# A change to a kernel

A Trainium2 kernel in Tile for eight cores. Each change is traced through the code before it is run; then its result is given, and at the end why.

## The inputs

From the reference program:

~~~python
D_MODEL = 1024
BATCH = 1
SEQ = 1024
DEPTH = 1
MLSTM_HEADS = 4
MLSTM_HEAD_DIM = D_MODEL // MLSTM_HEADS
MLSTM_WIDTH = MLSTM_HEADS * MLSTM_HEAD_DIM
MLSTM_CONV = 4
MLSTM_CHUNK = 128
ATTN_GROUPS = ((128, 1), (512, 4), (2048, 16))
ATTN_HEADS_PER_GROUP = 8
ATTN_HEAD_DIM = 64
ATTN_N_GROUPS = len(ATTN_GROUPS)
ATTN_HEADS = ATTN_N_GROUPS * ATTN_HEADS_PER_GROUP
ATTN_WIDTH = ATTN_HEADS * ATTN_HEAD_DIM
ATTN_OUT = ATTN_HEADS_PER_GROUP * ATTN_HEAD_DIM
ATTN_BLOCK = 128
N_BUCKETS = 32
MAX_DISTANCE = 2048
D_FF = -(-8 * D_MODEL // (3 * 256)) * 256
EPS = 1e-6
IN_SIZES = (MLSTM_WIDTH, MLSTM_WIDTH, MLSTM_WIDTH, 2 * MLSTM_HEADS, MLSTM_WIDTH,
            ATTN_WIDTH, ATTN_WIDTH, ATTN_WIDTH, 2 * D_MODEL)
IN_WIDTH = sum(IN_SIZES)
kernel_name = "hybrid_mlstm_dilated_swa_gated"
_drawn_inputs = setup_float32
def setup_float32(seed: int = 0) -> dict:
    key = jax.random.key(0)
    ks = jax.random.split(key, 20)
    nrm = lambda k, shape, scale: jax.random.normal(k, shape, jnp.float32) * scale
    x = jax.random.normal(ks[0], (BATCH, SEQ, D_MODEL), jnp.float32)
    norm_mix_g = 1.0 + nrm(ks[1], (DEPTH, D_MODEL), 0.02)
    w_in = nrm(ks[2], (DEPTH, D_MODEL, IN_WIDTH), D_MODEL ** -0.5)
    ig_bias = nrm(ks[3], (DEPTH, MLSTM_HEADS), 0.1)
    fg_bias = jnp.linspace(3.0, 6.0, MLSTM_HEADS, dtype=jnp.float32)[None] + nrm(ks[4], (DEPTH, MLSTM_HEADS), 0.1)
    b_gate_if = jnp.concatenate([ig_bias, fg_bias], axis=-1)
    conv_w = nrm(ks[5], (DEPTH, MLSTM_CONV, 2 * MLSTM_WIDTH), MLSTM_CONV ** -0.5)
    conv_b = nrm(ks[6], (DEPTH, 2 * MLSTM_WIDTH), 0.02)
    mlstm_norm_g = 1.0 + nrm(ks[7], (DEPTH, MLSTM_WIDTH), 0.02)
    w_proj_a = nrm(ks[8], (DEPTH, MLSTM_WIDTH, D_MODEL), MLSTM_WIDTH ** -0.5)
    w_proj_b = nrm(ks[9], (DEPTH, ATTN_OUT, D_MODEL), ATTN_OUT ** -0.5)
    w_out = nrm(ks[10], (DEPTH, D_MODEL, D_MODEL), D_MODEL ** -0.5)
    norm_ffn_g = 1.0 + nrm(ks[11], (DEPTH, D_MODEL), 0.02)
    w_gate = nrm(ks[12], (DEPTH, D_MODEL, D_FF), D_MODEL ** -0.5)
    w_up = nrm(ks[13], (DEPTH, D_MODEL, D_FF), D_MODEL ** -0.5)
    w_down = nrm(ks[14], (DEPTH, D_FF, D_MODEL), D_FF ** -0.5)
    rel_bias = nrm(ks[15], (N_BUCKETS, ATTN_HEADS), 0.5)
    norm_final_g = 1.0 + nrm(ks[16], (D_MODEL,), 0.02)
    return {"x": x, "norm_mix_g": norm_mix_g, "w_in": w_in, "b_gate_if": b_gate_if,
            "conv_w": conv_w, "conv_b": conv_b, "mlstm_norm_g": mlstm_norm_g,
            "w_proj_a": w_proj_a, "w_proj_b": w_proj_b, "w_out": w_out,
            "norm_ffn_g": norm_ffn_g, "w_gate": w_gate, "w_up": w_up, "w_down": w_down,
            "rel_bias": rel_bias, "norm_final_g": norm_final_g}
def setup_float32(seed=0):
    import zlib
    import numpy as np
    out = dict(_drawn_inputs(seed))
    spreads = {}
    factors = {'norm_mix_g': 4.859,
     'conv_b': 64.0,
     'mlstm_norm_g': 22.676,
     'norm_ffn_g': 10.653,
     'norm_final_g': 23.332}
    for name, (base, spread) in spreads.items():
        noise = np.random.default_rng([zlib.crc32(name.encode()), seed]).standard_normal(out[name].shape)
        drawn = base * np.exp(spread * noise) if base else spread * noise
        out[name] = __import__('jax').numpy.asarray(drawn.astype(out[name].dtype))
    for name, factor in factors.items():
        out[name] = (out[name] * factor).astype(out[name].dtype)
    return out
def setup_inputs():
    return {k: jnp.asarray(v).astype(jnp.bfloat16) for k, v in setup_float32(0).items()}
~~~

## The kernel

This version passes the check below. Parts that the changes do not touch are left out, as marked.

~~~python
import contextlib
import math
import ml_dtypes
import numpy as np
import concourse.bass as bass
import concourse.tile as tile
from concourse import mybir
from concourse.replica_groups import get_cc_xor_peer_info, get_hbm_peer
BF = mybir.dt.bfloat16
F32 = mybir.dt.float32
ALU = mybir.AluOpType
ACTF = mybir.ActivationFunctionType
AX = mybir.AxisListType
S = 1024
D = 1024
KT = 8
EPS = 1e-6
NEG = -30000.0
C_V = 2048
C_IF = 3072
C_O = 3080
C_QA = 4104
C_KA = 5640
C_VA = 7176
C_G = 8712
DFF = 2816
NFF = DFF // 128
GROUPS = [list(range(8))]
def input_shard_spec():
    return {}
def _bucket(n):
    n = np.asarray(n)
    nf = np.maximum(n, 1).astype(np.float32)
    large = 16 + (np.log(nf / np.float32(16)) / np.float32(math.log(2048 / 16)) * np.float32(16)).astype(np.int32)
    large = np.minimum(large, 31)
    return np.where(n < 16, n, large)
# ... lines 37 to 49 left out
def kernel(tc: tile.TileContext, ins: dict, outs: list) -> None:
    with tc.manual_schedule():
        _kernel(tc, ins, outs)
def _kernel(tc, ins, outs):
# ... lines 54 to 66 left out
    scr_f = nc.dram_tensor("scr_f", [128, 1152], BF)
    scr_v = nc.dram_tensor("scr_v", [1024, 128], BF)
# ... lines 69 to 72 left out
    def kx(ap):
        return ap.rearrange("(k p) c -> p k c", p=128)
    issued = []
    def wdma(out, in_, depth=3):
        i = nc.sync.dma_start(out=out, in_=in_)
        if len(issued) >= depth:
            tc.add_manual_dep(
                i.ins, issued[-depth].ins.name,
                mybir.DependencyInfo(mybir.DependencyClass.Sync, mybir.DependencyReason.DATA), reason="bounded queue",
            )
        issued.append(i)
    def wload(dst, src, kt, step=2, depth=3):
        for k0 in range(0, kt, step):
            k1 = min(k0 + step, kt)
            wdma(dst[:, k0:k1, :], kx(src[k0 * 128 : k1 * 128, :]), depth)
    with contextlib.ExitStack() as es:
# ... lines 89 to 91 left out
        def psg(shape, dt=F32, name="g"):
            return ps.tile(shape, dt, tag="g", bufs=5, name=name)
        idb = cpool.tile([128, 128], BF, name="idb")
        idf = cpool.tile([128, 128], F32, name="idf")
        ones128 = cpool.tile([128, 128], F32, name="ones128")
        onb = cpool.tile([128, 128], BF, name="onb")
        nhalf = cpool.tile([128, 4], F32, name="nhalf")
        cols = cpool.tile([128, 16], F32, name="cols")
        xoT = cpool.tile([128, KT, 128], BF, name="xoT")
        rG = cpool.tile([128, 2, 8, 128], BF, name="rG")
        rA = cpool.tile([128, 8, 2, 128], BF, name="rA")
        ryb = cpool.tile([64, 8, 128], BF, name="ryb")
        wb = cpool.tile([128, 4, D], BF, name="wb")
        p1 = es.enter_context(contextlib.ExitStack())
        a1 = p1.enter_context(tc.sbuf_pool(name="a1", bufs=1))
        aX = es.enter_context(tc.sbuf_pool(name="aX", bufs=1, side="right"))
        qx = aX.tile([128, 8320], BF, tag="x", name="qx")
# ... lines 109 to 112 left out
        xts = [a0.tile([128, D], BF, name=f"xt{t}") for t in range(8)]
        gr = a0.tile([16, 128], BF, name="gr")
        cpr = a0.tile([5, 384], BF, name="cpr")
        tabr = a0.tile([32, 3, 8], BF, name="tabr")
        sel = a0.tile([33, 1152], BF, name="sel")
        wA = wpool.tile([128, KT, 768], BF, tag="w", name="wA")
        wB = wpool.tile([128, KT, 834], BF, tag="w", name="wB")
        wk, watt, wq = wA[:, :, 0:128], wA[:, :, 128:512], wA[:, :, 512:768]
        wv, wva, wo, wg = wB[:, :, 0:130], wB[:, :, 130:322], wB[:, :, 322:578], wB[:, :, 578:834]
        wif = aH.tile([128, KT, 8], BF, name="wif")
        own_s = pid_s * 128
        oth_s = (pid_s // 2) * 256 + 128 - (pid_s % 2) * 128
        nc.vector.memset(onb[:], 1.0)
        nc.vector.memset(ones128[:], 1.0)
        nc.sync.dma_start(out=idb[:], in_=c_idb[:])
        dmy = cpool.tile([128, 4], F32, name="dmy")
        nc.scalar.dma_start(out=gr[0:8, :], in_=ins["norm_mix_g"][0].rearrange("(k p) -> k p", p=128))
        nc.scalar.dma_start(out=gr[8:16, :], in_=ins["norm_ffn_g"][0].rearrange("(k p) -> k p", p=128))
        for t in range(8):
            nc.sync.dma_start(out=xts[t][:], in_=x[t * 128 : (t + 1) * 128, :])
            if t == 0:
                nc.scalar.activation(dmy[:], ones128[:, 0:4], ACTF.Square)
            if t == 3:
                nc.scalar.dma_start(out=idf[:], in_=c_f32[:, 0:128])
        att_cols = ((C_KA, 0), (C_KA, 1), (C_QA, 0), (C_QA, 1), (C_QA, 2), (C_KA, 2))
        for j in (0, 1, 4, 5, 2, 3):
            base, g = att_cols[j]
            wdma(watt[:, :, 64 * j : 64 * j + 64], kx(w_in[:, bass.ds(pid_s * 64 + (base + 512 * g), 64)]))
        wdma(wk, kx(w_in[:, bass.ds(own_s + 1024, 128)]))
        nc.sync.dma_start(out=wif[:], in_=kx(w_in[:, C_IF : C_IF + 8]))
        for i, o in enumerate((own_s + 1024, own_s, oth_s)):
            nc.sync.dma_start(out=cpr[0:4, 128 * i : 128 * i + 128], in_=ins["conv_w"][0][:, bass.ds(o, 128)])
            nc.sync.dma_start(out=cpr[4:5, 128 * i : 128 * i + 128], in_=ins["conv_b"][:, bass.ds(o, 128)])
        wdma(wv[:, :, 0:128], kx(w_in[:, bass.ds(own_s + C_V, 128)]))
        nc.gpsimd.dma_start(out=tabr[:], in_=ins["rel_bias"][:, :].rearrange("b (g h) -> b g h", g=3))
        nc.gpsimd.dma_start(out=sel[:], in_=c_sel[:])
        hT = aH.tile([128, KT, S + 4], BF, name="hT")
        rb = aH.tile([128, S + 4], F32, name="rb")
        kraw = a1.tile([128, S + 4], BF, tag="kx", name="kraw")
        k_own = a1.tile([128, S], BF, name="k_own")
        k_oth = a1.tile([128, S], BF, name="k_oth")
        v_own = a1.tile([128, 8, 129], BF, name="v_own")
        v_oth = a1.tile([128, 8, 129], BF, name="v_oth")
        va = aH.tile([128, 8, 256], BF, name="va")
        va12 = aH.tile([128, 2, 8, 128], BF, name="va12")
        msgA = a1.tile([128, 8, 2, 128], BF, name="msgA")
        nc.gpsimd.memset(nhalf[:], -0.5)
        nc.gpsimd.memset(hT[:, :, 0:4], 0.0)
        nc.gpsimd.memset(rb[:, 0:4], 0.0)
        nc.gpsimd.memset(kraw[:, 0:4], 0.0)
        bias2 = aH.tile([128, 64, 2], BF, name="bias2")
        nc.gpsimd.memset(bias2[:], NEG)
        nc.gpsimd.memset(v_own[:, :, 128:129], 1.0)
        cc1 = p1.enter_context(
            tc.collective(
                replica_groups=GROUPS, shared_outs=[rG[:], rA[:], ryb[:], k_oth[:], v_oth[:]], sems=6
            )
        )
        nc.gpsimd.memset(va[:, :, 192:256], 1.0)
        nc.gpsimd.memset(msgA[:], 0.0)
        nc.gpsimd.memset(va12[:, :, :, 64:128], 1.0)
        warm = psg([128, 128], name="warm")
        for i in range(32):
            nc.tensor.matmul(warm[:], lhsT=onb[:], rhs=onb[:], start=True, stop=True)
        pgr = psg([128, 16], BF, name="pgr")
        nc.tensor.transpose(pgr[:], gr[:], idb[0:16, 0:16])
        nc.vector.tensor_copy(cols[:], pgr[:])
        ss = a1.tile([128, 8], F32, name="ss")
        rT = a1.tile([128, 8], F32, name="rT")
        def hts(k, a, n):
            return hT[:, k, 4 + a : 4 + a + n]
        def xsquare(t):
            junk = a0.tile([128, D], BF, tag="junk", bufs=1, name="junk")
            nc.scalar.activation(junk[:], xts[t][:], ACTF.Square, accum_out=ss[:, t : t + 1])
        def xquarter(qd):
            for h in range(2):
                pt = psg([128, 4, 256], BF, name="pt")
                for u in range(2):
                    for kk in range(4):
                        k = 4 * h + kk
                        nc.tensor.transpose(
                            pt[:, kk, u * 128 : (u + 1) * 128], xts[2 * qd + u][:, k * 128 : (k + 1) * 128], idb[:]
                        )
                nc.vector.tensor_tensor(
                    hT[:, 4 * h : 4 * h + 4, 4 + qd * 256 : 4 + (qd + 1) * 256], pt[:],
                    cols[:, 4 * h : 4 * h + 4].unsqueeze(2).to_broadcast([128, 4, 256]), ALU.mult,
                )
        def token_scale(n):
            s4 = slice(4 * n, 4 * n + 4)
            nc.gpsimd.tensor_scalar(rT[:, s4], ss[:, s4], 1.0 / D, EPS, ALU.mult, ALU.add)
            nc.gpsimd.tensor_tensor(rT[:, s4], rT[:, s4], nhalf[:], ALU.pow)
        def token_bcast(n):
            prb = psg([128, 512], name="prb")
            for t in range(4):
                nc.tensor.matmul(
                    prb[:, t * 128 : (t + 1) * 128], lhsT=rT[:, 4 * n + t : 4 * n + t + 1].to_broadcast([128, 128]),
                    rhs=idf[:], start=True, stop=True,
                )
            nc.scalar.copy(rb[:, 4 + 512 * n : 4 + 512 * n + 512], prb[:])
        def rbs(n):
            return rb[:, 4 + 512 * n : 516 + 512 * n]
        def kmm(n):
            pp = psg([128, 512], name="pk")
            for k in range(KT):
                nc.tensor.matmul(
                    pp[:], lhsT=wk[:, k, :], rhs=hts(k, n * 512, 512), start=(k == 0), stop=(k == KT - 1)
                )
            return pp
        def kevac(n, pp):
            nc.vector.tensor_tensor(kraw[:, 4 + n * 512 : 4 + (n + 1) * 512], pp[:], rbs(n), ALU.mult)
        def kproj(n):
            kevac(n, kmm(n))
        qA, k01 = qx[:, 4224:5248], qx[:, 5248:6272]
        qC, k2 = qx[0:64, 6272:7296], qx[0:64, 7296:8320]
        def attproj(j, n):
            sl = slice(n * 512, (n + 1) * 512)
            pp = psg([128, 512], name="patt")
            for k in range(KT):
                nc.tensor.matmul(
                    pp[:], lhsT=watt[:, k, j * 128 : (j + 1) * 128], rhs=hts(k, n * 512, 512),
                    start=(k == 0), stop=(k == KT - 1),
                )
            return pp
        def attevac(j, n, pp):
            sl = slice(n * 512, (n + 1) * 512)
            r_ = rbs(n)
            if j == 0:
                nc.vector.tensor_tensor(k01[:, sl], pp[:], r_, ALU.mult)
            elif j == 1:
                nc.vector.scalar_tensor_tensor(qA[:, sl], pp[:], 0.125, r_, ALU.mult, ALU.mult)
            else:
                nc.vector.scalar_tensor_tensor(qC[:, sl], pp[0:64, :], 0.125, r_[0:64, :], ALU.mult, ALU.mult)
                nc.vector.tensor_tensor(
                    k2.rearrange("p (b a i) -> p i b a", b=8, a=2)[:, n * 32 : (n + 1) * 32, :, :],
                    pp[64:128, :].rearrange("p (i b a) -> p i b a", b=8, a=2),
                    r_[64:128, :].rearrange("p (i b a) -> p i b a", b=8, a=2), ALU.mult,
                )
# ... lines 250 to 252 left out
        taba = a1.tile([33, 3], BF, name="taba")
# ... lines 254 to 257 left out
        fsb = a0.tile([128, 1152], BF, name="fsb")
# ... lines 259 to 273 left out
        bifs = a1.tile([128, 2], F32, name="bifs")
        bias01 = aH.tile([128, 2, 256], BF, name="bias01")
        b2tmp = aH.tile([128, 64], BF, name="b2tmp")
# ... lines 277 to 284 left out
        bif = a1.tile([128, 8], BF, name="bif")
        nc.sync.dma_start(out=bif[:], in_=ins["b_gate_if"][:, :].to_broadcast([128, 8]))
        tri = a1.tile([128, 128], F32, name="tri")
        nc.sync.dma_start(out=tri[:], in_=c_f32[:, 128:256])
        tmask = a1.tile([128, 2, 128], F32, name="tmask")
        nc.sync.dma_start(out=tmask[:].rearrange("p a b -> p (a b)"), in_=c_tm[:, bass.ds((pid_s % 2) * 256, 256)])
        gmb = a1.tile([128, 256], BF, name="gmb")
# ... lines 292 to 300 left out
        wdma(wg, kx(w_in[:, bass.ds(pid_s * 256 + C_G, 256)]))
        wload(wb, ins["w_proj_b"][0], 4)
        wa = wpool.tile([128, 8, 1024], BF, tag="w", name="wa")
        wload(wa, ins["w_proj_a"][0], 8)
        wout = wpool.tile([128, 8, 1024], BF, tag="w", name="wout")
        wload(wout, ins["w_out"][0], 8)
        def att(j, n):
            attevac(j, n, attproj(j, n))
        hq = qx[:, 0:4224].rearrange("p (k j t) -> p k j t", k=KT, j=4)
        rbq = aH.tile([128, 4, 132], F32, name="rbq")
        def halo(js):
            for j in js:
                o = (pid_g % 2) * 128 + 256 * j
                nc.gpsimd.tensor_copy(hq[:, :, j, :], hT[:, :, bass.ds(o, 132)])
                nc.gpsimd.tensor_copy(rbq[:, j, :], rb[:, bass.ds(o, 132)])
        att(0, 0)
        token_scale(1)
        att(2, 0)
        att(1, 0)
        pcv = psg([128, 3, 8], BF, name="pcv")
        ccv = a1.tile([128, 3, 8], F32, name="ccv")
        for c in range(3):
            nc.tensor.transpose(pcv[:, c, 0:5], cpr[:, c * 128 : (c + 1) * 128], idb[0:5, 0:5])
        nc.vector.tensor_copy(ccv[:, :, 0:5], pcv[:, :, 0:5])
        nc.vector.tensor_copy(wv[:, :, 128:129], wif[:, :, bass.ds(pid_v // 2, 1)])
        nc.vector.tensor_copy(wv[:, :, 129:130], wif[:, :, bass.ds(pid_v // 2 + 4, 1)])
        for a in range(2):
            nc.vector.tensor_copy(bias2[64 * a : 64 * a + 64, :, a], b2tmp[64 * a : 64 * a + 64, :])
        p0.close()
        pa3 = es.enter_context(contextlib.ExitStack())
        a3 = pa3.enter_context(tc.sbuf_pool(name="a3", bufs=1, side="right", reuse_waits="tile"))
        Sx = []
        for l, c0 in enumerate((0, 128, 0, 512, 0)):
            sx = a3.tile([128, S - c0], F32, name=f"sx{l}")
            Sx.append((sx, c0))
        mx = a3.tile([128, S], F32, tag="f4", name="mx")
        mxb = a3.tile([128, S], BF, tag="h2", name="mxb")
        am = a3.tile([128, 8], BF, name="am")
        def addbias(p, bias):
            nc.tensor.matmul(p, lhsT=idb[:], rhs=bias, start=False, stop=True, skip_group_check=True)
        def score(l, n):
            sl = slice(n * 512, (n + 1) * 512)
            p = psg([128, 512], name="pS0")
            if l == 0:
                for t in range(4):
                    ks = slice((n * 4 + t) * 128, (n * 4 + t + 1) * 128)
                    nc.tensor.matmul(
                        p[:, t * 128 : (t + 1) * 128], lhsT=k01[0:64, ks], rhs=qA[0:64, ks], start=True, stop=True
                    )
                nc.vector.tensor_tensor(
                    Sx[0][0][:, sl].rearrange("p (t i) -> p t i", t=4), p[:].rearrange("p (t i) -> p t i", t=4),
                    bias01[:, 0, 0:128].unsqueeze(1).to_broadcast([128, 4, 128]), ALU.add,
                )
            elif l == 1:
                ts = [t for t in range(4) if n * 4 + t > 0]
                for t in ts:
                    T = n * 4 + t
                    nc.tensor.matmul(
                        p[:, t * 128 : (t + 1) * 128], lhsT=k01[0:64, (T - 1) * 128 : T * 128],
                        rhs=qA[0:64, T * 128 : (T + 1) * 128], start=True, stop=True,
                    )
                f = ts[0] * 128
                nc.vector.tensor_tensor(
                    Sx[1][0][:, n * 512 + f - 128 : n * 512 + 384].rearrange("p (t i) -> p t i", i=128),
                    p[:, f:512].rearrange("p (t i) -> p t i", i=128),
                    bias01[:, 0, 128:256].unsqueeze(1).to_broadcast([128, len(ts), 128]), ALU.add,
                )
            elif l in (2, 3):
                dn_ = l - 2
                ks = slice((n - dn_) * 512, (n - dn_ + 1) * 512)
                for r in range(4):
                    nc.tensor.matmul(
                        p[:].rearrange("p (i r) -> p r i", r=4)[:, r, :],
                        lhsT=k01[64:128, ks].rearrange("p (i r) -> p r i", r=4)[:, r, :],
                        rhs=qA[64:128, sl].rearrange("p (i r) -> p r i", r=4)[:, r, :], start=True, stop=True,
                    )
                c0 = Sx[l][1]
                nc.vector.tensor_tensor(
                    Sx[l][0][:, n * 512 - c0 : (n + 1) * 512 - c0].rearrange("p (i r) -> p i r", r=4),
                    p[:].rearrange("p (i r) -> p i r", r=4),
                    bias01[:, 1, dn_ * 128 : dn_ * 128 + 128].unsqueeze(2).to_broadcast([128, 128, 4]), ALU.add,
                )
            else:
                for b in range(8):
                    nc.tensor.matmul(
                        p[:].rearrange("p (i b a) -> p b i a", b=8, a=2)[:, b, :, :],
                        lhsT=k2[:, b * 128 : (b + 1) * 128],
                        rhs=qC[:, sl].rearrange("p (i b a) -> p b i a", b=8, a=2)[:, b, :, :],
                        start=(b == 0), stop=False, skip_group_check=True,
                    )
                addbias(
                    p[:].rearrange("p (i b a) -> p i b a", b=8, a=2),
                    bias2[:, n * 32 : (n + 1) * 32, :].unsqueeze(2).to_broadcast([128, 32, 8, 2]),
                )
                nc.scalar.copy(Sx[4][0][:, sl], p[:])
        def premax(n):
            a0_, b0_ = n * 512, (n + 1) * 512
            sl = slice(a0_, b0_)
            nc.vector.tensor_tensor(mx[:, sl], Sx[0][0][:, sl], Sx[2][0][:, sl], ALU.max)
            lo = max(a0_, 128)
            nc.vector.tensor_tensor(mx[:, lo:b0_], mx[:, lo:b0_], Sx[1][0][:, lo - 128 : b0_ - 128], ALU.max)
            if n == 1:
                nc.vector.tensor_tensor(mx[:, sl], mx[:, sl], Sx[3][0][:], ALU.max)
        def lastmax(n):
            sl = slice(n * 512, (n + 1) * 512)
            nc.vector.tensor_tensor(mxb[:, sl], mx[:, sl], Sx[4][0][:, sl], ALU.max)
        def rowmax(n):
            pmx = psg([128, 4, 128], BF, name="pmx")
            for t in range(4):
                nc.tensor.transpose(pmx[:, t, :], mxb[:, (4 * n + t) * 128 : (4 * n + t + 1) * 128], idb[:])
            nc.vector.tensor_reduce(am[:, 4 * n : 4 * n + 4], pmx[:], AX.X, ALU.max)
        P = []
# ... lines 413 to 415 left out
        def softmaxrow(n):
            Ab = psg([128, 512], name="Ab")
            for t in range(4):
                nc.tensor.matmul(
                    Ab[:, t * 128 : (t + 1) * 128], lhsT=am[:, 4 * n + t : 4 * n + t + 1].to_broadcast([128, 128]),
                    rhs=idb[:], start=True, stop=True,
                )
            Abs = a3.tile([128, 512], F32, tag="abs", bufs=1, name="Abs")
            nc.scalar.copy(Abs[:], Ab[:])
            Abt[n] = (Ab, Abs)
        def softsub(n, ls, eng):
            a0_, b0_ = n * 512, (n + 1) * 512
            src = Abt[n][0] if eng is nc.vector else Abt[n][1]
            for l in ls:
                sx, c0 = Sx[l]
                lo = max(a0_, c0)
                if lo >= b0_:
                    continue
                eng.tensor_tensor(
                    sx[:, lo - c0 : b0_ - c0], sx[:, lo - c0 : b0_ - c0], src[:, lo - a0_ :], ALU.subtract
                )
        def softexp(n, ls):
            a0_, b0_ = n * 512, (n + 1) * 512
            for l in ls:
                sx, c0 = Sx[l]
                lo = max(a0_, c0)
                if lo >= b0_:
                    continue
                nc.scalar.activation(P[l][:, lo - c0 : b0_ - c0], sx[:, lo - c0 : b0_ - c0], ACTF.Exp)
        ifp = a1.tile([128, 8, 2], F32, name="ifp")
        def vproj(ts):
            for t in ts:
                pv = psg([128, 130], name="pv")
                for k in range(KT):
                    nc.tensor.matmul(pv[:], lhsT=hts(k, t * 128, 128), rhs=wv[:, k, :], start=(k == 0), stop=(k == KT - 1))
                nc.scalar.mul(v_own[:, t, 0:128], pv[:, 0:128], rT[:, t : t + 1])
                nc.scalar.mul(ifp[:, t, :], pv[:, 128:130], rT[:, t : t + 1])
        def vaproj(ts):
            for t in ts:
                pv = psg([128, 192], name="pva")
                for k in range(KT):
                    nc.tensor.matmul(pv[:], lhsT=hts(k, t * 128, 128), rhs=wva[:, k, :], start=(k == 0), stop=(k == KT - 1))
                nc.scalar.mul(va[:, t, 0:192], pv[:], rT[:, t : t + 1])
        qraw = a1.tile([128, 2, 4, 132], BF, name="qraw")
        qT = [a1.tile([128, 4, 128], BF, name=f"qT{c}") for c in range(2)]
        par_v = pid_v % 2
        pqs = {}
        def qhalf(c, jj):
            pp = psg([128, 264], name="pq")
            for k in range(KT):
                nc.tensor.matmul(
                    pp[:], lhsT=wq[:, k, c * 128 : (c + 1) * 128],
                    rhs=hq[:, k, 2 * jj : 2 * jj + 2, :].rearrange("p j t -> p (j t)"),
                    start=(k == 0), stop=(k == KT - 1),
                )
            pqs[c, jj] = pp
        def qhevac(c, jj):
            ppv = pqs[c, jj][:].rearrange("p (j t) -> p j t", j=2).unsqueeze(1)
            nc.vector.tensor_tensor(
                qraw[:, bass.ds(par_v if c == 0 else 1 - par_v, 1), 2 * jj : 2 * jj + 2, :], ppv,
                rbq[:, 2 * jj : 2 * jj + 2, :].unsqueeze(1), ALU.mult,
            )
        ybf = a1.tile([128, 4, 128], BF, name="ybf")
        ryv = ryb[:].rearrange("p (j a) c -> p a j c", a=2)
        kacc = a1.tile([128, S], F32, tag="so", name="kacc")
        ktmp = a1.tile([128, S], F32, tag="mg", name="ktmp")
        def kconv(n):
            o = 512 * n
            acc, tmp = kacc[:, o : o + 512], ktmp[:, o : o + 512]
            nc.gpsimd.tensor_scalar(acc, kraw[:, 1 + o : 513 + o], ccv[:, 0, 0:1], ccv[:, 0, 4:5], ALU.mult, ALU.add)
            for j in range(1, 4):
                nc.gpsimd.tensor_scalar(tmp, kraw[:, 1 + j + o : 513 + j + o], ccv[:, 0, j : j + 1], 0.0, ALU.mult, ALU.add)
                nc.gpsimd.tensor_tensor(acc, acc, tmp, ALU.add)
        qacc = a3.tile([128, 2, 4, 128], F32, tag="f4", name="qacc")
        def qconv(js):
            w = ccv[:, 1, :]
            for j in js:
                if j == 0:
                    nc.vector.tensor_scalar(qacc[:, 0], qraw[:, 0, :, 1:129], w[:, 0:1], w[:, 4:5], ALU.mult, ALU.add)
                else:
                    nc.vector.scalar_tensor_tensor(
                        qacc[:, 0], qraw[:, 0, :, 1 + j : 129 + j], w[:, j : j + 1], qacc[:, 0], ALU.mult, ALU.add
                    )
        ktv = ktmp[:].rearrange("p (c j t) -> p c j t", c=2, j=4)
        def qconv_pool():
            w = ccv[:, 2, :]
            nc.gpsimd.tensor_scalar(qacc[:, 1], qraw[:, 1, :, 1:129], w[:, 0:1], w[:, 4:5], ALU.mult, ALU.add)
            for j in range(1, 4):
                nc.gpsimd.tensor_scalar(ktv[:, 1], qraw[:, 1, :, 1 + j : 129 + j], w[:, j : j + 1], 0.0, ALU.mult, ALU.add)
                nc.gpsimd.tensor_tensor(qacc[:, 1], qacc[:, 1], ktv[:, 1], ALU.add)
        def qtanh(c):
            nc.scalar.activation(ktv[:, c], qacc[:, c], ACTF.Tanh, scale=0.5)
        def qsilu(c):
            nc.vector.scalar_tensor_tensor(qT[c][:], ktv[:, c], 1.0, qacc[:, c], ALU.add, ALU.mult)
        def own(src, name):
            o = a1.tile([128, 4], F32, name=name)
            nc.vector.tensor_copy(
                o[:].unsqueeze(2), src[:].rearrange("q (j p) -> q j p", p=2)[:, :, bass.ds(pid_v % 2, 1)]
            )
            return o
        def a2a(i, dst, src):
            return cc1.remote_dma_broadcast_einops(dst, src, remote_sem=cc1.sems[i], rearrange="R P S F -> S P R F")
        Mb = ps.tile([128, 512], F32, tag="mb", bufs=1, name="Mb")
        Ws = []
        Mds = []
        def wmask(j0):
            Md = a1.tile([128, 2, 128], F32, tag="Md", bufs=4, name="Md")
            nc.vector.tensor_tensor(
                Md[:], Mb[:, j0 * 128 : (j0 + 1) * 128].unsqueeze(1).to_broadcast([128, 2, 128]), tmask[:], ALU.add
            )
            Mds.append(Md)
        def wexp(j0):
            n = (4 - j0) * 128
            for i in (2 * j0, 2 * j0 + 1):
                W = a1.tile([128, n], BF, name=f"W{i}")
                nc.scalar.activation(W[:, 0:128], Mds[j0][:, i % 2, :], ACTF.Exp, bias=av[:, i : i + 1], scale=-1.0)
                if n > 128:
                    nc.scalar.activation(W[:, 128:n], Mb[:, (j0 + 1) * 128 :], ACTF.Exp, bias=av[:, i : i + 1], scale=-1.0)
                Ws.append(W)
        def wblock(i):
            j0 = i // 2
            n = (4 - j0) * 128
            pS = psg([128, 512], name="pSm")
            for c in range(2):
                nc.tensor.matmul(
                    pS[:, 0:n], lhsT=(k_own, k_oth)[c][:, i * 128 : (i + 1) * 128],
                    rhs=qT[c][:, j0:4, :].rearrange("p j t -> p (j t)"), start=(c == 0), stop=(c == 1),
                )
            nc.vector.scalar_tensor_tensor(Ws[i][:], pS[:, 0:n], 1.0 / 64, Ws[i][:], ALU.mult, ALU.mult)
        gu = []
        wd = []
        def load_gu(c, pool, **kw):
            n = 512 if c < 5 else 256
            t_ = pool.tile([128, 8, 2, n], BF, name=f"gu{c}", **kw)
            d = 4 if c < 3 else 5
            wload(t_[:, :, 0, :], ins["w_gate"][0][:, c * 512 : c * 512 + n], 8, depth=d)
            wload(t_[:, :, 1, :], ins["w_up"][0][:, c * 512 : c * 512 + n], 8, depth=d)
            gu.append(t_)
        halo((0, 1))
        token_bcast(1)
        kproj(0)
        kconv(0)
        score(0, 0)
        score(1, 0)
        score(2, 0)
        premax(0)
        vproj(range(0, 4))
        halo((2, 3))
        rTo = own(rT, "rTo")
        nc.vector.tensor_scalar(rTo[:], rTo[:], 0.5, None, ALU.mult)
        nc.vector.tensor_scalar(gmb[:], gmb[:], 0.5, None, ALU.mult)
        nc.vector.tensor_copy(bifs[:, 0:1], bif[:, bass.ds(pid_v // 2, 1)])
        nc.vector.tensor_copy(bifs[:, 1:2], bif[:, bass.ds(pid_v // 2 + 4, 1)])
        att(2, 1)
        vproj((4, 5))
        score(4, 0)
        lastmax(0)
        vproj((6, 7))
        rowmax(0)
        ig = a1.tile([128, 8], F32, name="ig")
        fg = a1.tile([128, 8], F32, name="fg")
        fe = a1.tile([128, 8], F32, name="fe")
        nc.vector.tensor_scalar(fg[:], ifp[:, :, 1], bifs[:, 1:2], None, ALU.add)
        nc.vector.tensor_scalar(ig[:], ifp[:, :, 0], bifs[:, 0:1], None, ALU.add)
        nc.scalar.activation(fe[:], fg[:], ACTF.Abs)
        nc.scalar.activation(fe[:], fe[:], ACTF.Exp, scale=-1.0)
        nc.scalar.activation(fe[:], fe[:], ACTF.Ln, bias=1.0)
        pk1 = kmm(1)
        softmaxrow(0)
        softsub(0, (0, 1), nc.vector)
        lf = a1.tile([128, 8], F32, name="lf")
        nc.vector.scalar_tensor_tensor(lf[:], fg[:], 0.0, fe[:], ALU.min, ALU.subtract)
        kevac(1, pk1)
        kconv(1)
        pB = psg([128, 16], name="pB")
        nc.tensor.matmul(pB[:, 0:8], lhsT=tri[:], rhs=lf[:], start=True, stop=True)
        nc.tensor.matmul(pB[:, 8:16], lhsT=ones128[:], rhs=lf[:], start=True, stop=True)
        pp01 = attproj(0, 1)
        tot = a1.tile([128, 8], F32, name="tot")
        nc.vector.tensor_copy(tot[:], pB[:, 8:16])
        carry = a1.tile([128, 8], F32, name="carry")
        nc.vector.memset(carry[:, 0:1], 0.0)
        nc.vector.tensor_tensor_scan(carry[:, 1:8], ones128[:, 0:7], tot[:, 0:7], 0.0, ALU.mult, ALU.add)
        Bt = a1.tile([128, 8], F32, name="Bt")
        nc.vector.tensor_tensor(Bt[:], pB[:, 0:8], carry[:], ALU.add)
        av = a1.tile([128, 8], F32, name="av")
        nc.vector.tensor_tensor(av[:], ig[:], Bt[:], ALU.subtract)
        softsub(0, (2, 4), nc.vector)
        attevac(0, 1, pp01)
        softexp(0, (0, 1, 2, 4))
        paT = psg([8, 128], name="paT")
        nc.tensor.transpose(paT[:], av[:], idf[:])
        pp11 = attproj(1, 1)
        aT = a1.tile([8, 128], F32, name="aT")
        nc.vector.tensor_copy(aT[:], paT[:])
        cm = a1.tile([8, 128], F32, name="cm")
        nc.vector.tensor_tensor_scan(cm[:], ones128[0:8, :], aT[:], -1e30, ALU.mult, ALU.max)
        attevac(1, 1, pp11)
        pt1 = psg([1, 8], name="pt1")
        nc.tensor.transpose(pt1[:], cm[:, 127:128], idf[0:8, 0:8])
        qhalf(0, 0)
        tm = a1.tile([1, 8], F32, name="tm")
        nc.vector.memset(tm[:], 0.0)
        nc.vector.tensor_copy(tm[:, 1:8], pt1[:, 0:7])
        tmc = a1.tile([1, 8], F32, name="tmc")
        nc.vector.tensor_tensor_scan(tmc[:], ones128[0:1, 0:8], tm[:], 0.0, ALU.mult, ALU.max)
        qhevac(0, 0)
        pt2 = psg([8, 1], name="pt2")
        nc.tensor.transpose(pt2[:], tmc[:], idf[0:1, 0:1])
        qhalf(0, 1)
        pm = a1.tile([8, 1], F32, name="pm")
        nc.vector.tensor_copy(pm[:], pt2[:])
        Mrow = a1.tile([8, 128], F32, name="Mrow")
        nc.vector.tensor_scalar(Mrow[:], cm[:], pm[:], 0.0, ALU.max, ALU.max)
        qhevac(0, 1)
        pM = psg([128, 8], name="pM")
        nc.tensor.transpose(pM[:], Mrow[:], idf[0:8, 0:8])
        score(4, 1)
        score(0, 1)
        Mt = a1.tile([128, 8], F32, name="Mt")
        nc.vector.tensor_copy(Mt[:], pM[:])
        Mo = own(Mt, "Mo")
        em = a1.tile([128, 8], F32, name="em")
        nc.vector.tensor_tensor(em[:], Bt[:], Mt[:], ALU.add)
        score(1, 1)
        for j in range(4):
            nc.tensor.matmul(
                Mb[:, j * 128 : (j + 1) * 128], lhsT=Mo[:, j : j + 1].to_broadcast([128, 128]), rhs=idf[:],
                start=True, stop=True,
            )
        nc.scalar.activation(ktmp[:], kacc[:], ACTF.Tanh, scale=0.5)
        score(2, 1)
        qhalf(1, 0)
        qhevac(1, 0)
        qhalf(1, 1)
        score(3, 1)
        qhevac(1, 1)
        nc.vector.scalar_tensor_tensor(k_own[:], ktmp[:], 1.0, kacc[:], ALU.add, ALU.mult)
        for arm in tc.SwitchCoreId([mybir.EngineType.Pool], n=128):
            nbr = get_hbm_peer(arm.pa)
            assert nbr.peer_dma_mask.bit_count() == 16
            for i, (dst, src) in enumerate(((k_oth[:], k_own[:]), (v_oth[:], v_own[:]))):
                cc1.remote_dma(
                    dst, src, remote_sem=cc1.sems[3 + i], pid=nbr.peer_pid, routing_id=nbr.peer_routing_id,
                    dma_engine_mask=nbr.peer_dma_mask,
                )
        qconv_pool()
        xown = a1.tile([128, S + 4], BF, tag="kx", name="xown")
        nc.gpsimd.dma_start(out=xown[:, 0:D], in_=x[bass.ds(pid_g * 128, 128), :])
        load_gu(0, wpool, tag="w")
        premax(1)
        lastmax(1)
        nc.scalar.activation(em[:], em[:], ACTF.Exp, scale=-1.0)
        emo = own(em, "emo")
        vaproj((0, 1))
        for j0 in range(2):
            wmask(j0)
        wexp(0)
        vaproj((2, 3))
        rowmax(1)
        wexp(1)
        vaproj([4])
        softmaxrow(1)
        softsub(1, (3, 4), nc.gpsimd)
        softsub(1, (0, 1, 2), nc.vector)
        vaproj((5, 6, 7))
        qconv((0, 1, 2, 3))
        softexp(1, (0, 1, 2))
        qtanh(1)
        qsilu(1)
        qtanh(0)
        qsilu(0)
        for j0 in range(2, 4):
            wmask(j0)
        nc.sync.dma_start(out=scr_v[:].rearrange("(t p) c -> p t c", p=128), in_=va[:, :, 0:128])
        for n in range(2):
            nc.sync.dma_start(
                out=va12[:, 0, :, 0:64].rearrange("p (r n) c -> p r n c", n=2)[:, :, n, :],
                in_=bass.AP(scr_v, 512 * 128 * n, [[512, 128], [128, 4], [1, 64]]),
            )
        for a in range(2):
            nc.sync.dma_start(
                out=va12[64 * a : 64 * a + 64, 1, :, 0:64],
                in_=bass.AP(scr_v, 128 * a + 64, [[16 * 128, 64], [256, 8], [1, 64]]),
            )
        so = a1.tile([128, 4, 256], F32, tag="so", name="so")
        def oproj(j):
            po = psg([128, 256], name="po")
            for k in range(KT):
                nc.tensor.matmul(po[:], lhsT=hq[:, k, j, 4:132], rhs=wo[:, k, :], start=(k == 0), stop=(k == KT - 1))
            nc.scalar.activation(so[:, j, :], po[:], ACTF.Tanh, scale=rTo[:, j : j + 1])
            nc.gpsimd.tensor_tensor(so[:, j, :], so[:, j, :], gmb[:], ALU.mult)
            nc.gpsimd.tensor_tensor(so[:, j, :], so[:, j, :], gmb[:], ALU.add)
        msgG = a1.tile([128, 2, 8, 128], BF, tag="mg", name="msgG")
        def gproj(i, n):
            pp = psg([128, 512], name="pg")
            for k in range(KT):
                nc.tensor.matmul(
                    pp[:], lhsT=wg[:, k, i * 128 : (i + 1) * 128], rhs=hts(k, n * 512, 512),
                    start=(k == 0), stop=(k == KT - 1),
                )
            nc.vector.scalar_tensor_tensor(pp[:], pp[:], 0.5, rbs(n), ALU.mult, ALU.mult)
            nc.scalar.activation(
                msgG[:, i, 4 * n : 4 * n + 4, :], pp[:].rearrange("p (t c) -> p t c", t=4), ACTF.Tanh
            )
        yas = {}
        def hblock(j):
            pN = psg([128, 257], name="pN")
            for vs, c0, c1 in ((v_own, 128, 257), (v_oth, 0, 128)):
                for i in range(2 * j + 2):
                    o = (j - i // 2) * 128
                    nc.tensor.matmul(
                        pN[:, c0:c1], lhsT=Ws[i][:, o : o + 128], rhs=vs[:, i, 0 : c1 - c0], start=(i == 0), stop=(i == 2 * j + 1)
                    )
            st = a1.tile([128, 6], F32, tag="bst", bufs=2, name="bst")
            mv = a1.tile([128, 2], F32, tag="bmv", bufs=2, name="bmv")
            dn = a1.tile([128, 1], F32, tag="dn", bufs=2, name="dn")
            rs = a1.tile([128, 1], F32, tag="rs", bufs=2, name="rs")
            nc.vector.scalar_tensor_tensor(dn[:], pN[:, 256:257], -1.0, emo[:, j : j + 1], ALU.mult, ALU.max)
            nc.vector.bn_stats(st[:], pN[:, 0:256])
            nc.vector.tensor_tensor(dn[:], pN[:, 256:257], dn[:], ALU.max)
            nc.vector.bn_aggr(mv[:], st[:])
            nc.vector.reciprocal(dn[:], dn[:])
            nc.vector.scalar_tensor_tensor(rs[:], mv[:, 1:2], dn[:], dn[:], ALU.mult, ALU.mult)
            nc.vector.tensor_scalar(rs[:], rs[:], EPS, None, ALU.add)
            t1 = a1.tile([128, 256], F32, tag="t1", bufs=2, name="t1")
            nc.vector.scalar_tensor_tensor(t1[:], pN[:, 0:256], mv[:, 0:1], so[:, j, :], ALU.subtract, ALU.mult)
            nc.gpsimd.tensor_tensor(rs[:], rs[:], nhalf[:, 0:1], ALU.pow)
            nc.gpsimd.tensor_tensor(rs[:], rs[:], dn[:], ALU.mult)
            ya = a1.tile([128, 256], BF, tag="ya", bufs=2, name="ya")
            nc.scalar.mul(ya[:], t1[:], rs[:])
            yas[j] = ya
        def hsend(j):
            pt = psg([128, 2, 128], BF, name="pya")
            for c in range(2):
                nc.tensor.transpose(pt[:, c, :], yas[j][:, c * 128 : (c + 1) * 128], idb[:])
            nc.vector.tensor_copy(
                msgA[:, 2 * j : 2 * j + 2, :, :].rearrange("p s c t -> p s (c t)")[:, bass.ds(pid_v % 2, 1), :],
                pt[:].rearrange("p c t -> p (c t)").unsqueeze(1),
            )
        O = ps.tile([128, S], F32, tag="o", bufs=1, name="O")
        def attout0():
            for T in range(8):
                nc.tensor.matmul(
                    O[:, T * 128 : (T + 1) * 128], lhsT=va[:, T, 128:256], rhs=P[0][:, T * 128 : (T + 1) * 128],
                    start=(T % 4 == 0), stop=False, skip_group_check=True,
                )
            for T in range(1, 8):
                nc.tensor.matmul(
                    O[:, T * 128 : (T + 1) * 128], lhsT=va[:, T - 1, 128:256], rhs=P[1][:, (T - 1) * 128 : T * 128],
                    start=False, stop=False, skip_group_check=True,
                )
        ybT = a3.tile([64, 8, 128], BF, name="ybT")
        def attout(n):
            sl = slice(n * 512, (n + 1) * 512)
            ov = O[:, sl].rearrange("p (i r) -> p r i", r=4)
            for r in range(4):
                nc.tensor.matmul(
                    ov[:, r, :], lhsT=va12[:, 0, 2 * r + n, :], rhs=P[2][:, sl].rearrange("p (i r) -> p r i", r=4)[:, r, :],
                    start=False, stop=False, skip_group_check=True,
                )
                if n == 1:
                    nc.tensor.matmul(
                        ov[:, r, :], lhsT=va12[:, 0, 2 * r, :], rhs=P[3].rearrange("p (i r) -> p r i", r=4)[:, r, :],
                        start=False, stop=False, skip_group_check=True,
                    )
            for b in range(8):
                nc.tensor.matmul(
                    O[:, sl].rearrange("p (i b a) -> p b i a", b=8, a=2)[:, b, :, :], lhsT=va12[:, 1, b, :],
                    rhs=P[4][:, sl].rearrange("p (i b a) -> p b i a", b=8, a=2)[:, b, :, :],
                    start=False, stop=(b == 7), skip_group_check=True,
                )
        rl = a3.tile([64, S], F32, tag="f4", name="rl")
        def attln():
            for n in range(2):
                nc.scalar.activation(rl[:, n * 512 : (n + 1) * 512], O[64:128, n * 512 : (n + 1) * 512], ACTF.Ln)
            for n in range(2):
                sl = slice(n * 512, (n + 1) * 512)
                nc.scalar.activation(rl[:, sl], rl[:, sl], ACTF.Exp, scale=-1.0)
        def attmul():
            for n in range(2):
                sl = slice(n * 512, (n + 1) * 512)
                nc.vector.tensor_tensor(
                    ybT[:, 4 * n : 4 * n + 4, :].rearrange("p t c -> p (t c)"), O[0:64, sl], rl[:, sl], ALU.mult
                )
        cc1.wait_inc(cc1.sems[3], 16, acquire=[k_oth[:]])
        cc1.wait_inc(cc1.sems[4], 16, acquire=[v_oth[:]])
        oproj(0)
        oproj(1)
        softexp(1, (3, 4))
        oproj(2)
        oproj(3)
        load_gu(1, aX, tag="x")
        wexp(2)
        wblock(0)
        wblock(1)
        wexp(3)
        wblock(2)
        wblock(3)
        attout0()
        wblock(4)
        wblock(5)
        wblock(6)
        wblock(7)
        hblock(0)
        attout(0)
        attout(1)
        hblock(1)
        attln()
        gproj(0, 0)
        hblock(2)
        hsend(0)
        attmul()
        inc_yb = a2a(2, ryb[:], ybT[:])
        gproj(0, 1)
        hblock(3)
        hsend(1)
        inc_g0 = a2a(0, rG[:, 0], msgG[:, 0])
        gproj(1, 0)
        hsend(2)
        hsend(3)
        inc_ya = a2a(1, rA[:].rearrange("p s a c -> p s (a c)"), msgA[:].rearrange("p s a c -> p s (a c)"))
        gproj(1, 1)
        inc_g1 = a2a(5, rG[:, 1], msgG[:, 1])
        pxo = psg([128, 8, 128], BF, name="pxo")
        for k in range(8):
            nc.tensor.transpose(pxo[:, k, :], xown[:, k * 128 : (k + 1) * 128], idb[:])
        nc.scalar.copy(xoT[:], pxo[:])
        cc1.wait_inc(cc1.sems[2], inc_yb, acquire=[ryb[:]])
        nc.vector.tensor_copy(ybf[0:64, :, :], ryv[:, 0, :, :])
        nc.vector.tensor_copy(ybf[64:128, :, :], ryv[:, 1, :, :])
        pbs = []
        for i in range(2):
            pb = psg([128, 4, 128], name="pb")
            for j in range(4):
                c = i * 4 + j
                for k in range(4):
                    nc.tensor.matmul(
                        pb[:, j, :], lhsT=wb[:, k, c * 128 : (c + 1) * 128], rhs=ybf[:, k, :], start=(k == 0), stop=(k == 3)
                    )
            pbs.append(pb)
        cc1.wait_inc(cc1.sems[1], inc_ya, acquire=[rA[:]])
        cc1.wait_inc(cc1.sems[0], inc_g0, acquire=[rG[:, 0]])
        cc1.wait_inc(cc1.sems[5], inc_g1, acquire=[rG[:, 1]])
        nc.scalar.activation(dmy[:], nhalf[:], ACTF.Silu)
        pa3.close()
        pH.close()
        p1.close()
        aw = es.enter_context(tc.sbuf_pool(name="aw", bufs=1, side="right", reuse_waits="tile"))
        a2 = es.enter_context(tc.sbuf_pool(name="a2", bufs=1, reuse_waits="tile"))
        every = [a2.tile([128, 8, 256], BF, name=f"every{i}") for i in range(4)]
        gfb = aw.tile([128, D], BF, name="gfb")
# ... lines 868 to 870 left out
        for c in range(3):
            n = 8 if c < 2 else 6
            t_ = wpool.tile([128, n, 1024], BF, tag="w", name=f"wd{c}")
# ... lines 874 to 881 left out
        yaT = a2.tile([128, 4, 256], BF, name="yaT")
        yaV = yaT[:].rearrange("p h (c t) -> p (h c) t", c=2)
        mT = a2.tile([128, 8, 128], BF, name="mT")
# ... lines 885 to 894 left out
        for i in range(2):
            pb = pbs[i]
            tb = a2.tile([128, 4, 128], F32, tag="tb", bufs=2, name="tb")
            for u in range(2):
                nc.vector.scalar_tensor_tensor(
                    tb[:, u::2, :], rGv[:, 4 + 2 * i : 6 + 2 * i, u, :], 1.0, pb[:, u::2, :], ALU.add, ALU.mult
                )
            tbs.append(tb)
        for i in range(4):
# ... lines 904 to 910 left out
            ta = a2.tile([128, 2, 128], F32, tag="ta", bufs=2, name="ta")
            nc.vector.scalar_tensor_tensor(ta[:], rGv[:, i, :, :], 1.0, pa[:], ALU.add, ALU.mult)
            nc.vector.tensor_tensor(
                mT[:, 2 * i : 2 * i + 2, :], ta[:], tbs[i // 2][:, 2 * (i % 2) : 2 * (i % 2) + 2, :], ALU.add
            )
        x1T = a2.tile([128, 8, 128], F32, tag="x1T", name="x1T")
        hfT = a2.tile([128, 8, 128], BF, name="hfT")
        sq = a2.tile([128, 8, 128], BF, name="sq")
        for i in range(4):
# ... lines 920 to 927 left out
            s2 = slice(2 * i, 2 * i + 2)
            nc.vector.scalar_tensor_tensor(x1T[:, s2, :], px[:], 0.5, xoT[:, s2, :], ALU.mult, ALU.add)
            nc.vector.tensor_tensor(
                hfT[:, s2, :], x1T[:, s2, :], cols[:, 8 + 2 * i : 10 + 2 * i].unsqueeze(2).to_broadcast([128, 2, 128]), ALU.mult
            )
            nc.scalar.activation(sq[:, s2, :], x1T[:, s2, :], ACTF.Square)
        rbm = a2.tile([128, 128], F32, name="rbm")
        rtk = a2.tile([128, 1], F32, name="rtk")
        x1 = a2.tile([128, D], F32, name="x1")
        acts = []
        pd0 = ps.tile([128, 512], F32, tag="mb", bufs=1, name="pd0")
        pd1 = ps.tile([128, D], F32, tag="o", bufs=1, name="pd1")
        pd = (pd0[:], pd1[:, 0:512])
        def ffn(c):
# ... lines 942 to 944 left out
            for dst, u in ((pga, 0), (pup, 1)):
# ... lines 946 to 951 left out
                if c == 0 and u == 0:
                    pss = psg([128, 1], name="pss")
                    for k in range(8):
                        nc.tensor.matmul(pss[:], lhsT=sq[:, k, :], rhs=onb[:, 0:1], start=(k == 0), stop=(k == 7))
                    nc.vector.tensor_scalar(rtk[:], pss[:], 1.0 / D, EPS, ALU.mult, ALU.add)
                    nc.gpsimd.tensor_tensor(rtk[:], rtk[:], nhalf[:, 0:1], ALU.pow)
            if c == 0:
# ... lines 959 to 961 left out
            z = a2.tile([128, 4, 128], F32, tag="z", bufs=2, name="z")
# ... lines 963 to 965 left out
            sg = a2.tile([128, 4, 128], F32, tag="sg", bufs=2, name="sg")
            nc.scalar.activation(sg[:, 0:nj, :], z[:, 0:nj, :], ACTF.Silu)
            act = a2.tile([128, 4, 128], BF, name=f"act{c}")
            nc.vector.tensor_tensor(act[:, 0:nj, :], sg[:, 0:nj, :], pup[:, 0:nj, :], ALU.mult)
            acts.append(act)
        def down(fs, n):
            for f in fs:
                nc.tensor.matmul(
                    pd[n], lhsT=acts[f // 4][:, f % 4, :],
                    rhs=wd[f // 8][:, f % 8, n * 512 : (n + 1) * 512],
                    start=(f == 0), stop=(f == NFF - 1), skip_group_check=True,
                )
# ... lines 978 to 987 left out
        x2 = a2.tile([128, D], F32, tag="x1T", name="x2")
        ss3 = a2.tile([128, 2], F32, name="ss3")
        junk2 = a2.tile([128, 512], BF, name="junk2")
        r3 = a2.tile([128, 1], F32, name="r3")
        cc2.wait_entry_barrier(synchronizes=[e[:] for e in every])
        for n in range(2):
            down(range(16, NFF), n)
            sl = slice(n * 512, (n + 1) * 512)
            nc.vector.scalar_tensor_tensor(x2[:, sl], pd[n], rtk[:], x1[:, sl], ALU.mult, ALU.add)
            nc.scalar.activation(junk2[:], x2[:, sl], ACTF.Square, accum_out=ss3[:, n : n + 1])
            if n == 0:
                nc.vector.tensor_scalar(r3[:], ss3[:, 0:1], 1.0 / D, EPS, ALU.mult, ALU.add)
        nc.vector.scalar_tensor_tensor(r3[:], ss3[:, 1:2], 1.0 / D, r3[:], ALU.mult, ALU.add)
        nc.gpsimd.tensor_tensor(r3[:], r3[:], nhalf[:, 0:1], ALU.pow)
        for i in range(4):
# ... lines 1003 to 1026 left out
~~~

## The check

Each version is built for the chip and then run in the instruction-level simulator with its race detector on. The run must end, and the outputs must be finite and agree with the reference within bounds. A version can fail by a data race, a semaphore race, a deadlock, NaN or inf, wrong values, a read of memory that it has not written, or a refusal by the build. The simulator fills memory that was never written with NaN and refuses most reads of bytes that still belong to an earlier tile. Tile gives a tile its slot at its first write; tiles of one tag take their slots in the order in which the code first writes them, while other ready work may be reordered; a deadlock over slots is found when the kernel is built.

## Change 1, to the kernel above

~~~diff
--- before.py
+++ after.py
@@ -155,7 +155,6 @@
         v_oth = a1.tile([128, 8, 129], BF, name="v_oth")
         va = aH.tile([128, 8, 256], BF, name="va")
         va12 = aH.tile([128, 2, 8, 128], BF, name="va12")
-        msgA = a1.tile([128, 8, 2, 128], BF, name="msgA")
         nc.gpsimd.memset(nhalf[:], -0.5)
         nc.gpsimd.memset(hT[:, :, 0:4], 0.0)
         nc.gpsimd.memset(rb[:, 0:4], 0.0)
@@ -169,7 +168,6 @@
             )
         )
         nc.gpsimd.memset(va[:, :, 192:256], 1.0)
-        nc.gpsimd.memset(msgA[:], 0.0)
         nc.gpsimd.memset(va12[:, :, :, 64:128], 1.0)
         warm = psg([128, 128], name="warm")
         for i in range(32):
@@ -333,7 +331,7 @@
         for l, c0 in enumerate((0, 128, 0, 512, 0)):
             sx = a3.tile([128, S - c0], F32, name=f"sx{l}")
             Sx.append((sx, c0))
-        mx = a3.tile([128, S], F32, tag="f4", name="mx")
+        mx = a1.tile([128, S], F32, tag="ms", name="mx")
         mxb = a3.tile([128, S], BF, tag="h2", name="mxb")
         am = a3.tile([128, 8], BF, name="am")
         def addbias(p, bias):
@@ -581,10 +579,9 @@
         nc.scalar.activation(fe[:], fe[:], ACTF.Exp, scale=-1.0)
         nc.scalar.activation(fe[:], fe[:], ACTF.Ln, bias=1.0)
         pk1 = kmm(1)
-        softmaxrow(0)
-        softsub(0, (0, 1), nc.vector)
         lf = a1.tile([128, 8], F32, name="lf")
         nc.vector.scalar_tensor_tensor(lf[:], fg[:], 0.0, fe[:], ALU.min, ALU.subtract)
+        softmaxrow(0)
         kevac(1, pk1)
         kconv(1)
         pB = psg([128, 16], name="pB")
@@ -600,9 +597,9 @@
         nc.vector.tensor_tensor(Bt[:], pB[:, 0:8], carry[:], ALU.add)
         av = a1.tile([128, 8], F32, name="av")
         nc.vector.tensor_tensor(av[:], ig[:], Bt[:], ALU.subtract)
-        softsub(0, (2, 4), nc.vector)
+        softsub(0, (0, 1), nc.vector)
         attevac(0, 1, pp01)
-        softexp(0, (0, 1, 2, 4))
+        softexp(0, (0, 1))
         paT = psg([8, 128], name="paT")
         nc.tensor.transpose(paT[:], av[:], idf[:])
         pp11 = attproj(1, 1)
@@ -611,8 +608,10 @@
         cm = a1.tile([8, 128], F32, name="cm")
         nc.vector.tensor_tensor_scan(cm[:], ones128[0:8, :], aT[:], -1e30, ALU.mult, ALU.max)
         attevac(1, 1, pp11)
+        softsub(0, (2, 4), nc.vector)
         pt1 = psg([1, 8], name="pt1")
         nc.tensor.transpose(pt1[:], cm[:, 127:128], idf[0:8, 0:8])
+        softexp(0, (2, 4))
         qhalf(0, 0)
         tm = a1.tile([1, 8], F32, name="tm")
         nc.vector.memset(tm[:], 0.0)
@@ -644,13 +643,15 @@
                 start=True, stop=True,
             )
         nc.scalar.activation(ktmp[:], kacc[:], ACTF.Tanh, scale=0.5)
+        nc.vector.scalar_tensor_tensor(k_own[:], ktmp[:], 1.0, kacc[:], ALU.add, ALU.mult)
         score(2, 1)
+        score(3, 1)
+        for j0 in range(2):
+            wmask(j0)
         qhalf(1, 0)
         qhevac(1, 0)
         qhalf(1, 1)
-        score(3, 1)
         qhevac(1, 1)
-        nc.vector.scalar_tensor_tensor(k_own[:], ktmp[:], 1.0, kacc[:], ALU.add, ALU.mult)
         for arm in tc.SwitchCoreId([mybir.EngineType.Pool], n=128):
             nbr = get_hbm_peer(arm.pa)
             assert nbr.peer_dma_mask.bit_count() == 16
@@ -665,28 +666,32 @@
         load_gu(0, wpool, tag="w")
         premax(1)
         lastmax(1)
+        msgA = a1.tile([128, 8, 2, 128], BF, tag="ms", name="msgA")
         nc.scalar.activation(em[:], em[:], ACTF.Exp, scale=-1.0)
         emo = own(em, "emo")
-        vaproj((0, 1))
-        for j0 in range(2):
+        vaproj((0,))
+        wexp(0)
+        vaproj((1,))
+        for j0 in range(2, 4):
             wmask(j0)
-        wexp(0)
-        vaproj((2, 3))
+        vaproj((2,))
+        wexp(1)
+        vaproj((3,))
         rowmax(1)
-        wexp(1)
         vaproj([4])
+        qconv((0, 1))
         softmaxrow(1)
+        softsub(1, (0, 1, 2), nc.vector)
+        wexp(2)
         softsub(1, (3, 4), nc.gpsimd)
-        softsub(1, (0, 1, 2), nc.vector)
         vaproj((5, 6, 7))
-        qconv((0, 1, 2, 3))
+        qconv((2, 3))
         softexp(1, (0, 1, 2))
+        qtanh(0)
+        qsilu(0)
         qtanh(1)
         qsilu(1)
-        qtanh(0)
-        qsilu(0)
-        for j0 in range(2, 4):
-            wmask(j0)
+        wexp(3)
         nc.sync.dma_start(out=scr_v[:].rearrange("(t p) c -> p t c", p=128), in_=va[:, :, 0:128])
         for n in range(2):
             nc.sync.dma_start(
@@ -806,26 +811,24 @@
         oproj(2)
         oproj(3)
         load_gu(1, aX, tag="x")
-        wexp(2)
         wblock(0)
         wblock(1)
-        wexp(3)
+        attout0()
         wblock(2)
         wblock(3)
-        attout0()
+        attout(0)
+        attout(1)
+        attln()
         wblock(4)
         wblock(5)
         wblock(6)
         wblock(7)
         hblock(0)
-        attout(0)
-        attout(1)
         hblock(1)
-        attln()
         gproj(0, 0)
         hblock(2)
+        attmul()
         hsend(0)
-        attmul()
         inc_yb = a2a(2, ryb[:], ybT[:])
         gproj(0, 1)
         hblock(3)
~~~

### Trace

1. Hunks in order.
 - a) `msgA = a1.tile([128, 8, 2, 128], BF, name="msgA")` goes from the early a1 group.
 - b) `nc.gpsimd.memset(msgA[:], 0.0)` goes.
 - c) `mx` moves from pool a3 tag "f4" to pool a1 tag "ms".
 - d) `lf` is computed before `softmaxrow(0)`, and the softsub for (0, 1) moves down.
 - e) `softsub(0, (0, 1))` takes the place of (2, 4), and softexp is split.
 - f) `softsub(0, (2, 4))` and `softexp(0, (2, 4))` land around `pt1`; PSUM tag "g" is touched.
 - g) The `k_own` write, `score(3, 1)` and `wmask` 0 and 1 move up.
 - h) `msgA` is created with tag "ms" after `lastmax(1)`; wmask, wexp, vaproj, qconv, qtanh and qsilu are reordered.
 - i) `attout0`, `attout`, `attln` and `attmul` move among wblock and hblock; wexp(2) and wexp(3) have moved up.

2. Space for (a), (c) and (h). msgA is 8*2*128*2 = 4096 bytes per partition, and mx is 1024*4 = 4096 bytes. a1 loses one 4096-byte tile and gains one 4096-byte tag. In a3, tag "f4" still holds qacc at 2*4*128*4 = 4096 bytes and rl at 4096 bytes. Net growth is zero.

3. Is the shared slot "ms" a slot deadlock? Pool a1 has bufs=1. mx is first written in `premax(0)` and last read in `lastmax(1)`. msgA is first written in `hsend(0)`, on the Vector engine, much later in the code. The release depends only on Vector instructions that come before it, so no cycle arises.

4. qacc in "f4" is first written by `qconv_pool()` on Pool. It used to follow mx in that slot. Now it is the first tile there and rl follows it. rl is first written in `attln()`, after both `qsilu` calls have read qacc. That order holds.

5. PSUM tag "g", five slots, for (d) to (f). First writes run pk1, Ab, pB, pp01, paT, pp11, pt1. pp11 is the sixth, and pk1 was released by `kevac(1, pk1)`. pt1 is the seventh: pB is last read by `Bt`, before it, and Ab by `softsub(0, (2, 4))`, which also stands before pt1. At most Ab, pB, pp01, paT and pp11 are open together, which is five. No later allocation has to wait on an instruction that stands after it.

6. Is softexp ahead of softsub anywhere? For n = 0: (0, 1) are subtracted and then exponentiated, and (2, 4) are subtracted before `pt1` and exponentiated after it. For l = 3, `lo = max(0, 512)` equals b0_, so it is skipped. For n = 1: (0, 1, 2) are subtracted on Vector and (3, 4) on Pool from `Abs`, and softexp(1, (3, 4)) remains after `oproj(1)`. Each exponent follows its subtraction, and Tile tracks the dependencies. Pool reads the SBUF copy Abs, not PSUM, as the Trainium skill's PSUM page requires.

7. The k_own move. `ktmp` is written by the Tanh on the line before, and kacc is complete after `kconv(1)`. `qconv_pool` overwrites `ktv[:, 1]`, part of ktmp, only afterwards. The remote send of k_own still follows its write. The reversed qtanh order writes `ktv[:, 0]` and then `ktv[:, 1]`; the latter's Pool temporary use is finished in program order. Sound.

8. wmask and wexp. `wmask(0)` and `wmask(1)` read Mb after the four matmuls that fill it, and tmask was loaded earlier. Md has bufs=4 for four tiles. The wexp calls run 0, 1, 2, 3, so Ws is appended as W0 to W7; wexp(2) reads Mds[2], appended by the loop over (2, 3) before it. av is ready. wblock(i) finds Ws[i] for every i from 0 to 7.

9. qconv is split as (0, 1) and (2, 3): j = 0 initialises and j = 1, 2, 3 accumulate, in unchanged order, all before `qtanh(0)`.

10. Attention output. `attout0` now follows wblock(1); P[0] and P[1] are complete for both n, and va is written for t = 0 to 7 plus its ones columns. It starts the banks at T = 0 and T = 4 with start=True. `attout(0)` and `attout(1)` need P[3] and P[4], exponentiated after `oproj(1)`, and va12, loaded by DMA earlier. `attln` reads O rows 64 to 127 after both, and `attmul` precedes the send of ybT. O is a separate "o" tile, so pS and pN matmuls between do not touch its bits. The definition of P is left out, but these reads keep their order after its writes.

11. Who writes msgA now? The only printed writer is hsend, whose destination is `msgA[:, 2 * j : 2 * j + 2, :, :].rearrange("p s c t -> p s (c t)")[:, bass.ds(pid_v % 2, 1), :]`. The view for j has shape [128, 2, 256], and the dynamic index takes one of the two s rows. On core 0 (parity 0), j = 0 writes s = 0, j = 1 writes s = 2, j = 2 writes s = 4 and j = 3 writes s = 6. Rows 1, 3, 5 and 7 get nothing. On an odd core the written rows are 1, 3, 5, 7 and rows 0, 2, 4, 6 get nothing. So 4*2*128*2 = 2048 of the 4096 bytes per partition are unwritten.

12. Who covered the other rows? Formerly `nc.gpsimd.memset(msgA[:], 0.0)` did. Does a replacement stand beside the new tile? The lines there are `lastmax(1)`, the tile call, and then the `em` activation. No memset appears, and the stretch from there to the send is printed in full. The tile call itself writes nothing.

13. Who reads them? `inc_ya = a2a(1, ..., msgA[:].rearrange("p s a c -> p s (a c)"))` sends all eight s rows, one to each destination. The source therefore includes the four untouched rows on every core. Those bytes last held mx, fp32 maxima written by premax in the slot of tag "ms", and they have never been written under the name msgA. This read is of an earlier tile's data. If it went through, rA on the receivers would hold halves of fp32 words taken as bf16 where zeros were expected.

14. Does anything earlier fail? Steps 2 to 10 turn up no race or cycle. The three other sends (ybT, msgG[:, 0], k_own with v_own) read fully written sources. The inc_yb send precedes the msgA one and is unaffected.

15. Weighing. The memset is gone while hsend still fills only alternate destination rows, and the broadcast reads the whole tile. This is certain on every schedule and every core. Wrong values could at most be the consequence if the read were let through; the simulator's refusal of bytes that belong to an earlier tile should come first. The forecast is a failure at the msgA send, as a read of another tile's data.

Verdict before the run: it reads memory that it has not written, or goes out of bounds (chance of passing: 3 in 100).

### Result

The version read memory that it had not written, or went out of bounds.

~~~text
concourse.bass_interp.WorkerFailure: Worker process crashed during simulation: 1 (exit code 1), 2 (exit code 1), 3 (exit code 1), 4 (exit code 1), 7 (exit code 1), 8 (exit code 1)
Worker 1 raised RuntimeError: Attempt to read data for sbuf tensor msgA_1100 (id: 106) accessed memory that's potentially conflicting with
- mx_450 (line 334, id: 72)
(The other workers' errors are in this exception's `raised`, and on stderr.)
~~~

## Trying a fix

Steps 11 to 13 found it: `msgA_1100` is read by the `inc_ya` send while its four rows skipped by `hsend` still belong to `mx_450`, the tile of line 334 in the shared slot "ms". The repair must zero `msgA` before `hsend`.

~~~diff
--- before.py
+++ after.py
@@ -668,4 +668,5 @@
         lastmax(1)
         msgA = a1.tile([128, 8, 2, 128], BF, tag="ms", name="msgA")
+        nc.gpsimd.memset(msgA[:], 0.0)
         nc.scalar.activation(em[:], em[:], ACTF.Exp, scale=-1.0)
         emo = own(em, "emo")
~~~

The memset writes all eight rows, so the send reads only `msgA`, with zeros where `hsend` writes nothing. It becomes the first write of the slot and waits for `lastmax(1)`, whose inputs need no later Pool instruction, so no cycle forms. The later `softsub` on Pool and the `hsend` copies follow it. Space is unchanged. What remains is a fault in the reordered softmax or convolution work that the crash hid; the trace found none. Chance of passing: 91 in 100.

The patched version passed the check.

The pass confirms that a full clear of `msgA` before `hsend` cures the fault, and no second fault showed; the patched version was not run on a chip. The forecast's "the first write of the slot" is false: `premax(0)` writes `mx` there earlier, so the memset is the first write of `msgA`. Its "must zero `msgA` before `hsend`" is too strict: zeroing only the four rows that `hsend` skips, at any place after `lastmax(1)` and before the send, would cover the same bytes. The patch restores the clear that hunk (b) removed, at a later place, and keeps the shared slot and the reordering. No other printed place needs mending.

## Why change 1 failed

The rule is the check's: most reads of bytes that still belong to an earlier tile are refused, and this send's read was. Before the change, `msgA` had its own space, and the early `nc.gpsimd.memset(msgA[:], 0.0)` wrote every byte before `hsend` wrote its half.

A chip would send halves of fp32 maxima in those rows (not run). Whether that does harm is not shown: the lines that consume `rA` are left out.

The trace in hindsight. The forecast was right, and steps 11 to 13 decided it.

Step 5 is false in "At most Ab, pB, pp01, paT and pp11 are open together": `Bt` reads pB and `attevac(0, 1, pp01)` reads pp01 before paT, so in code order the peak of that list is three.

Step 14 is false in "The three other sends": `cc1` has five besides msgA, with k_own, v_own, ybT, msgG[:, 0] and msgG[:, 1].

"Where zeros were expected" in step 13 rests on left-out consumers of `rA`. The run reached simulation, so the build found no slot deadlock (step 3). The pass of the patched version settles, for the simulator, the reorderings in steps 4 to 10.

To carry over. When a tile that was cleared early is moved into a slot shared with an earlier tile, count the bytes its remaining writers cover against the bytes its readers take. If the readers take bytes that the writers leave out, most such reads are refused unless those bytes are written after the earlier tile's last use and before the read. A full clear does this, but it must also precede the partial writes, or it would erase them.
